# A change to a kernel

A Trainium2 kernel in Tile. Each change is traced through the code before it is run; then its result is given, and at the end why.

## The inputs

From the reference program:

~~~python
D_MODEL = 1024
BATCH = 1
SEQ = 256
DEPTH = 2
MEM_LEN = 256
CONV_WIDTH = 256
CONV_K = 3
RET_HEADS = 4
RET_QK_DIM = 64
RET_V_DIM = 128
RET_CHUNK = 128
RET_QK = RET_HEADS * RET_QK_DIM
RET_V = RET_HEADS * RET_V_DIM
ROPE_BASE = 10000.0
SG_GROUPS = 4
SG_GROUP_DIM = 64
SG_WIDTH = SG_GROUPS * SG_GROUP_DIM
SG_CHUNK = 128
N_BRANCH = 3
XA_HEADS = 4
XA_HEAD_DIM = D_MODEL // XA_HEADS
D_FF = -(-8 * D_MODEL // (3 * 256)) * 256
EPS = 1e-6
IN_WIDTHS = (CONV_WIDTH, CONV_WIDTH, CONV_WIDTH,
             RET_QK, RET_QK, RET_V, RET_V,
             2 * SG_WIDTH,
             N_BRANCH * D_MODEL)
IN_COLS = int(sum(IN_WIDTHS))
IN_SPLITS = [int(s) for s in np.cumsum(IN_WIDTHS)[:-1]]
kernel_name = "hybrid_conv_retention_sgu_xattn_block"
_drawn_inputs = setup_inputs
def setup_inputs(seed: int = 0) -> dict:
    key = jax.random.key(seed)
    ks = jax.random.split(key, 32)
    L = DEPTH
    f32 = jnp.float32
    def w(k, shape, fan_in):
        return jax.random.normal(k, shape, f32) * (fan_in ** -0.5)
    def gain(k, shape):
        return 1.0 + 0.02 * jax.random.normal(k, shape, f32)
    return {
        "x": jax.random.normal(ks[0], (BATCH, SEQ, D_MODEL), f32),
        "mem": jax.random.normal(ks[1], (BATCH, MEM_LEN, D_MODEL), f32),
        "norm_mix": gain(ks[2], (L, D_MODEL)),
        "w_in": w(ks[3], (L, D_MODEL, IN_COLS), D_MODEL),
        "conv_w": 0.5 * jax.random.normal(ks[4], (L, CONV_K, CONV_WIDTH), f32),
        "w_a_out": w(ks[5], (L, CONV_WIDTH, D_MODEL), CONV_WIDTH),
        "ret_gn": gain(ks[6], (L, RET_V)),
        "w_b_out": w(ks[7], (L, RET_V, D_MODEL), RET_V),
        "sg_ln": gain(ks[8], (L, SG_WIDTH)),
        "sg_w": w(ks[9], (L, SG_GROUPS, SG_CHUNK, SG_CHUNK), SG_CHUNK),
        "sg_b": 1.0 + 0.1 * jax.random.normal(ks[10], (L, SG_GROUPS, SG_CHUNK), f32),
        "w_c_out": w(ks[11], (L, SG_WIDTH, D_MODEL), SG_WIDTH),
        "w_o": w(ks[12], (L, D_MODEL, D_MODEL), D_MODEL),
        "norm_xa": gain(ks[13], (L, D_MODEL)),
        "norm_mem": gain(ks[14], (L, D_MODEL)),
        "xa_q": w(ks[15], (L, D_MODEL, D_MODEL), D_MODEL),
        "xa_k": w(ks[16], (L, D_MODEL, D_MODEL), D_MODEL),
        "xa_v": w(ks[17], (L, D_MODEL, D_MODEL), D_MODEL),
        "xa_o": w(ks[18], (L, D_MODEL, D_MODEL), D_MODEL),
        "norm_ffn": gain(ks[19], (L, D_MODEL)),
        "w1": w(ks[20], (L, D_MODEL, D_FF), D_MODEL),
        "w3": w(ks[21], (L, D_MODEL, D_FF), D_MODEL),
        "w2": w(ks[22], (L, D_FF, D_MODEL), D_FF),
        "final_norm": gain(ks[23], (D_MODEL,)),
    }
def setup_inputs(seed=0):
    import zlib
    import numpy as np
    out = dict(_drawn_inputs(seed))
    spreads = {}
    factors = {'ret_gn': 6.311,
     'sg_ln': 8.0,
     'norm_xa': 8.0,
     'norm_mem': 8.0,
     'norm_ffn': 3.065,
     'final_norm': 2.906}
    for name, (base, spread) in spreads.items():
        noise = np.random.default_rng([zlib.crc32(name.encode()), seed]).standard_normal(out[name].shape)
        drawn = base * np.exp(spread * noise) if base else spread * noise
        out[name] = __import__('jax').numpy.asarray(drawn.astype(out[name].dtype))
    for name, factor in factors.items():
        out[name] = (out[name] * factor).astype(out[name].dtype)
    return out
~~~

## The kernel

This version passes the check below.

~~~python
import math
from contextlib import ExitStack
import numpy as np
import concourse.bass as bass
import concourse.tile as tile
from concourse import mybir
from concourse.masks import make_identity
from concourse._compat import with_exitstack
F32 = mybir.dt.float32
F32R = mybir.dt.float32r
AF = mybir.ActivationFunctionType
ALU = mybir.AluOpType
AX = mybir.AxisListType
P = 128
D = 1024
S = 256
L = 2
KT = D // P
FF = 2816
FT = FF // P
EPS = 1e-6
TW = 1024
LAYER_COLS = 163840
NPAR = 48
WARM = 9
AHEAD = 1
IN = dict(ax=0, ac=256, ab=512, q=768, k=1024, v=1280, g=1792, z=2304, gates=2816)
class InOrder:
    def __init__(self, tc, engine):
        self.tc, self.engine, self.last = tc, engine, None
    def __getattr__(self, name):
        def issue(*args, **kwargs):
            ins = getattr(self.engine, name)(*args, **kwargs)
            ins = getattr(ins, "ins", ins)
            if self.last is not None:
                self.tc.add_manual_dep(
                    ins, self.last, mybir.DependencyInfo(mybir.DependencyClass.NoSync, mybir.DependencyReason.DATA),
                    reason="issue order")
            self.last = ins.name
            return ins
        return issue
@with_exitstack
def decoder_trunk(ctx: ExitStack, tc: tile.TileContext, a, out):
    nc = tc.nc
    V, A, G, T = nc.vector, nc.scalar, nc.gpsimd, InOrder(tc, nc.tensor)
    const = ctx.enter_context(tc.tile_pool(name="const", bufs=1))
    res = ctx.enter_context(tc.tile_pool(name="res", bufs=1))
    wts = ctx.enter_context(tc.tile_pool(name="wts", bufs=3))
    wrk = ctx.enter_context(tc.tile_pool(name="wrk", bufs=2))
    psm = ctx.enter_context(tc.tile_pool(name="psm", bufs=2, space=bass.MemoryType.PSUM))
    pss = ctx.enter_context(tc.tile_pool(name="pss", bufs=4, space=bass.MemoryType.PSUM))
    def tt(e, o, x, y, op):
        e.tensor_tensor(o, x, y, op=op)
    def f32(t):
        return t.bitcast(F32)
    def mid(t, n):
        return t.unsqueeze(1).broadcast_to([t.shape[0], n, t.shape[1]])
    ws = a["ws"]
    tiles = ws.shape[0]
    state = dict(pos=0, loaded=0)
    ready = []
    later = []
    def fetch():
        n = state["loaded"]
        if n == tiles:
            return
        state["loaded"] = n + 1
        raw = wts.tile([P, TW], F32, tag="raw", name=f"raw{n}", bufs=5)
        hi = wts.tile([P, TW], F32R, tag="hi", name=f"hi{n}", bufs=4)
        lo = wts.tile([P, TW], F32R, tag="lo", name=f"lo{n}", bufs=4)
        w = TW if n else TW // 2
        for c in range(0, TW, w):
            sl = slice(c, c + w)
            nc.sync.dma_start(raw[:, sl], ws[n, :, sl])
            A.activation(hi[:, sl], raw[:, sl], AF.Copy)
            tt(V, lo[:, sl], raw[:, sl], f32(hi[:, sl]), ALU.subtract)
        if n >= 4 and later:
            later.pop(0)()
        ready.append((hi, lo))
    def weights(cols):
        pos = state["pos"]
        while state["loaded"] <= min(pos // TW + AHEAD, tiles - 1):
            fetch()
        o = pos % TW
        state["pos"] = pos + cols
        hi, lo = ready[pos // TW]
        return hi[:, o:o + cols], lo[:, o:o + cols]
    def chunk_T(xs, kt, name, hooks=None, ps=None, ks=None):
        if ps is None:
            ps = psm.tile([P, 2, 2, S], F32, tag="mm", name=name)
        for k in ks or range(kt):
            if hooks and k in hooks:
                hooks[k]()
            wh, wl = weights(2 * P)
            x = xs(k)
            for i in range(2):
                c = slice(i * P, (i + 1) * P)
                T.matmul(ps[:, i].rearrange("p t s -> p (t s)"), wh[:, c], x.rearrange("p t s -> p (t s)"),
                         start=(k == 0), stop=False, skip_group_check=True)
                T.matmul(ps[:, i, 1], wl[:, c], x[:, 0], start=False, stop=(k == kt - 1), skip_group_check=True)
        return ps
    def chunk_N(xs, name, hooks=None, n=512):
        ps = psm.tile([P, 2, 512], F32, tag="mm", name=name)
        for k in range(KT):
            if hooks and k in hooks:
                hooks[k]()
            wh, wl = weights(n)
            x = xs(k)
            for b in range(2):
                sl = slice(b * P, (b + 1) * P)
                T.matmul(ps[:, b, 0:n], x[:, 1, sl], wh, start=(k == 0), stop=False)
                T.matmul(ps[:, b, 0:n], x[:, 0, sl], wh, start=False, stop=False)
                T.matmul(ps[:, b, 0:n], x[:, 0, sl], wl, start=False, stop=(k == KT - 1))
        return ps[:, :, 0:n]
    def chunk_y(xs, kt, name, n=2):
        ps = pss.tile([P, 2, S], F32, tag="sm", name=name)
        for k in range(kt):
            wh, wl = weights(n * P)
            x = xs(k)
            for i in range(n):
                c = slice(i * P, (i + 1) * P)
                T.matmul(ps[:, i], wh[:, c], x[:, 0], start=(k == 0 and i == 0), stop=False, skip_group_check=True)
                T.matmul(ps[:, i], wh[:, c], x[:, 1], start=False, stop=False, skip_group_check=True)
                T.matmul(ps[:, i], wl[:, c], x[:, 0], start=False, stop=(k == kt - 1 and i == n - 1),
                         skip_group_check=True)
        return ps
    def of(t, k0=0):
        return lambda k: t[:, k0 + k]
    def summed(ps):
        t = wrk.tile([P, 2, S], F32, tag="ev", name="ev", bufs=4)
        A.activation(t, ps[:, :, 1], AF.Copy)
        tt(V, t, ps[:, :, 0], t, ALU.add)
        return t
    def split(hl, x, scale=None):
        hi, lo = (hl[:, 0], hl[:, 1]) if len(hl.shape) == 3 else (hl[:, :, 0], hl[:, :, 1])
        if scale is None:
            A.activation(hi, x, AF.Copy)
            tt(V, lo, x, f32(hi), ALU.subtract)
        else:
            A.activation(hi, x, AF.Copy, scale=scale)
            V.scalar_tensor_tensor(lo, x, scale, f32(hi), ALU.mult, ALU.subtract)
    xT = res.tile([P, KT, S], F32, name="xT")
    xs = res.tile([P, KT, 2, S], F32R, name="xs")
    par = const.tile([P, L, NPAR], F32, name="par")
    A.dma_start(par, a["par"])
    ones = const.tile([P, P], F32, name="ones")
    V.memset(ones, 1.0)
    eps = const.tile([P, 1], F32, name="eps")
    V.memset(eps, EPS)
    A.activation(eps, eps, AF.Copy)
    warm = pss.tile([P, 512], F32, tag="sm", name="warm")
    for i in range(WARM):
        T.matmul(warm[:, 0:P], ones, ones, start=(i == 0), stop=(i == WARM - 1))
    ident = const.tile([P, P], F32, name="ident")
    make_identity(nc, ident)
    cs = const.tile([P, 2, 2, 64], F32, name="cs")
    dec = const.tile([P, 4, S], F32, name="dec")
    tril = const.tile([P, P], F32, name="tril")
    sgg = const.tile([P, L, 256], F32, name="sgg")
    gfin = const.tile([P, KT], F32, name="gfin")
    for t, n in ((cs, "cs"), (dec, "dec"), (tril, "tril"), (gfin, "gfin")):
        later.append(lambda t=t, n=n: nc.sync.dma_start(t, a[n]))
    later.append(lambda: nc.sync.dma_start(sgg, a["sgg"].partition_broadcast(P)))
    def param(l, name):
        o, n = dict(g_mix=(0, 8), g_xa=(8, 8), g_mem=(16, 8), g_ffn=(24, 8), gn=(32, 4),
                    conv=(36, 6), sgb=(42, 4))[name]
        return par[:, l, o:o + n]
    def add_squares(acc, x, first):
        sq = wrk.tile([P, 2, S], F32, tag="sq", name="sq", bufs=2)
        tt(G, sq, x, x, ALU.mult)
        if first:
            tt(G, acc, sq[:, 0], sq[:, 1], ALU.add)
        else:
            for i in range(2):
                tt(G, acc, acc, sq[:, i], ALU.add)
    def rstd_cols(accs, name):
        ps = pss.tile([P, 2], F32, tag="sm", name=f"{name}_ps")
        for i, acc in enumerate(accs):
            for b in range(2):
                T.matmul(ps[:, b:b + 1], acc[:, b * P:(b + 1) * P], ones[:, 0:1],
                         start=(i == 0 and b == 0), stop=(i == len(accs) - 1 and b == 1), skip_group_check=True)
        rn = wrk.tile([P, 4], F32, tag="rn", name=name, bufs=3)
        r, v = rn[:, 0:2], rn[:, 2:4]
        V.tensor_scalar(v, ps, 1.0 / D, EPS, ALU.mult, ALU.add)
        A.activation(r, v, AF.Sqrt)
        V.reciprocal(r, r)
        tt(V, v, v, r, ALU.mult)
        V.scalar_tensor_tensor(v, v, -0.5, r, ALU.mult, ALU.mult)
        V.scalar_tensor_tensor(r, v, 1.5, r, ALU.add, ALU.mult)
        return r
    def rows(rn, name):
        ps = pss.tile([P, S], F32, tag="sm", name=name)
        for b in range(2):
            T.transpose(ps[:, b * P:(b + 1) * P], rn[:, b:b + 1].broadcast_to([P, P]), ident)
        return ps
    def rows_kept(rn, name, rb=None):
        if rb is None:
            rb = wrk.tile([P, S], F32, tag="rb", name=name, bufs=2)
        A.activation(rb, rows(rn, f"{name}_ps"), AF.Copy)
        return rb
    def prepare(j, acc, gain):
        for n in (2 * j, 2 * j + 1):
            split(xs[:, n], xT[:, n], gain[:, n:n + 1])
        add_squares(acc, xT[:, 2 * j:2 * j + 2], j == 0)
    def new_acc(name):
        return wrk.tile([P, S], F32, tag="acc", name=name, bufs=2)
    def residual(ps, j):
        x = xT[:, 2 * j:2 * j + 2]
        tt(V, x, ps[:, :, 1], x, ALU.add)
        tt(V, x, ps[:, :, 0], x, ALU.add)
    def transposes(src, f, name):
        ps = pss.tile([P, 2, S], F32, tag="sm", name=f"{name}{f}")
        for i in range(2):
            for b in range(2):
                T.transpose(ps[:, i, b * P:(b + 1) * P], src[:, b, (f + i) * P:(f + i + 1) * P], ident)
        return ps
    acc = new_acc("acc0")
    for j in range(4):
        nc.sync.dma_start(xT[:, 2 * j:2 * j + 2], a["xT"][:, 2 * j:2 * j + 2])
        prepare(j, acc, param(0, "g_mix"))
        fetch()
    rm = const.tile([P, S], F32, name="rm")
    for l in range(L):
        mb = wrk.tile([P, 11, 512], F32, tag="B", name=f"mixb{l}", bufs=1)
        mm_ = wrk.tile([P, 8, 512], F32, tag="M", name=f"mixm{l}", bufs=1)
        mo = wrk.tile([P, 8, 2, S], F32R, tag="op", name=f"mo{l}", bufs=2)
        def pair(x):
            return x.rearrange("p b (h d) -> p b h d", h=8)
        qk = chunk_N(of(xs), f"qk{l}")
        nrm = {}
        def mix_cols():
            nrm["rn"] = rstd_cols([acc], f"rn_mix{l}")
        def mix_rows():
            nrm["rb"] = rows_kept(nrm["rn"], f"rb_mix{l}")
        vv = chunk_N(of(xs), f"v{l}", {2: mix_cols, 6: mix_rows})
        rn, rb = nrm["rn"], nrm["rb"]
        r2 = wrk.tile([P, S], F32, tag="r2", name=f"r2{l}", bufs=1)
        tt(G, r2, rb, rb, ALU.mult)
        t, ra, rbb = pair(mb[:, 0:2]), pair(mb[:, 2:4]), pair(mb[:, 4:6])
        for b in range(2):
            A.activation(t[:, b].rearrange("p h d -> p (h d)"), qk[:, b], AF.Copy, scale=rn[:, b:b + 1])
            tt(G, ra[:, b], t[:, b], mid(cs[:, b, 0], 8), ALU.mult)
            tt(G, rbb[:, b, :, 0:32], t[:, b, :, 32:64], mid(cs[:, b, 1, 0:32], 8), ALU.mult)
            tt(G, rbb[:, b, :, 32:64], t[:, b, :, 0:32], mid(cs[:, b, 1, 32:64], 8), ALU.mult)
            tt(G, ra[:, b], ra[:, b], rbb[:, b], ALU.add)
        vs = mm_[:, 0:2]
        for b in range(2):
            A.activation(vs[:, b], vv[:, b], AF.Copy, scale=rn[:, b:b + 1])
        zz = chunk_N(of(xs), f"z{l}")
        zt = mb[:, 8:10]
        for b in range(2):
            A.activation(zt[:, b], zz[:, b], AF.Gelu_apprx_tanh, scale=rn[:, b:b + 1])
        qkT = mb[:, 6:8].rearrange("p i (f s) -> p i f s", f=2)
        for i in range(2):
            A.activation(qkT[:, i], transposes(ra.rearrange("p b h d -> p b (h d)"), 2 * i, f"qkT{l}"), AF.Copy)
        wm = wrk.tile([P, 4, P], F32, tag="wm", name="wm", bufs=1)
        nc.sync.dma_start(wm, a["wsT"][:, l])
        tt(G, wm, wm, mid(tril, 4), ALU.mult)
        st6 = wrk.tile([P, 2, 6], F32, tag="st6", name="st6")
        mv2 = wrk.tile([P, 2, 2], F32, tag="mv2", name="mv2")
        for b in range(2):
            V.bn_stats(st6[:, b], zt[:, b, 256:512])
            V.bn_aggr(mv2[:, b], st6[:, b])
        rs2 = wrk.tile([P, 2], F32, tag="rs2", name="rs2")
        A.activation(rs2, mv2[:, :, 1], AF.Sqrt, bias=eps)
        V.reciprocal(rs2, rs2)
        vn = mm_[:, 7].rearrange("p (b d) -> p b d", b=2)
        for b in range(2):
            V.tensor_scalar(vn[:, b], zt[:, b, 256:512], mv2[:, b, 0:1], rs2[:, b:b + 1], ALU.subtract, ALU.mult)
        tt(G, vn, vn, mid(sgg[:, l], 2), ALU.mult)
        gg = chunk_N(of(xs), f"g{l}")
        sg = mm_[:, 5:7]
        for b in range(2):
            A.activation(sg[:, b], gg[:, b], AF.Silu, scale=rn[:, b:b + 1])
        scT = mm_[:, 2:5].rearrange("p i s -> p (i s)").rearrange("p (h s) -> p h s", h=4)
        for h in range(4):
            ps = pss.tile([P, 512], F32, tag="sm", name=f"sc{l}_{h}")
            r = slice(64 * (h % 2), 64 * (h % 2) + 64)
            hp = h // 2
            T.matmul(ps[:, 0:256], qkT[r, 1, hp, 0:P], qkT[r, 0, hp, :], start=True, stop=True)
            T.matmul(ps[:, 256:384], qkT[r, 1, hp, P:S], qkT[r, 0, hp, P:S], start=True, stop=True)
            tt(V, scT[:, h, 0:256], ps[:, 0:256], dec[:, h], ALU.mult)
            tt(V, scT[:, h, 256:384], ps[:, 256:384], dec[:, h, 0:P], ALU.mult)
        tx = summed(chunk_T(of(xs), KT, f"ax{l}"))
        vm = pss.tile([P, 4, 2, 64], F32, tag="sm", name=f"vm{l}")
        for g in range(4):
            T.matmul(vm[:, g], wm[:, g], vn[:, :, g * 64:(g + 1) * 64], start=True, stop=True)
        su = mb[:, 10].rearrange("p (b d) -> p b d", b=2)
        for g in range(4):
            sl = slice(g * 64, (g + 1) * 64)
            V.scalar_tensor_tensor(su[:, :, sl], vm[:, g], param(l, "sgb")[:, g:g + 1], zt[:, :, sl], ALU.add, ALU.mult)
        zp = wrk.tile([P, 2, S + 2], F32, tag="zp", name="zp", bufs=1)
        G.memset(zp[:, :, 0:2], 0.0)
        tt(G, tx, tx, mid(r2, 2), ALU.mult)
        tc_ = summed(chunk_T(of(xs), KT, f"ac{l}"))
        tt(G, zp[:, :, 2:], tc_, tx, ALU.mult)
        yc = mb[:, 5].rearrange("p (i s) -> p i s", i=2)
        cw = param(l, "conv")
        for i in range(2):
            V.tensor_scalar_mul(yc[:, i], zp[:, i, 2:], cw[:, 4 + i:5 + i])
            V.scalar_tensor_tensor(yc[:, i], zp[:, i, 1:S + 1], cw[:, 2 + i:3 + i], yc[:, i], ALU.mult, ALU.add)
            V.scalar_tensor_tensor(yc[:, i], zp[:, i, 0:S], cw[:, i:i + 1], yc[:, i], ALU.mult, ALU.add)
        rr = mb[:, 0:2].rearrange("p b (h d) -> p b h d", h=4)
        st8 = wrk.tile([P, 8, 6], F32, tag="st8", name="st8")
        mv8 = wrk.tile([P, 8, 2], F32, tag="mv8", name="mv8")
        rs8 = wrk.tile([P, 8], F32, tag="rs8", name="rs8")
        os_ = []
        for b in range(2):
            ps = pss.tile([P, 512], F32, tag="sm", name=f"o{l}_{b}")
            os_.append(ps)
            for h in range(4):
                hs = slice(h * P, (h + 1) * P)
                T.matmul(ps[:, hs], scT[:, h, b * P:(b + 1) * P], vs[:, 0, hs], start=True, stop=(b == 0))
                if b:
                    T.matmul(ps[:, hs], scT[:, h, 256:384], vs[:, 1, hs], start=False, stop=True)
            for h in range(4):
                V.bn_stats(st8[:, 4 * b + h], ps[:, h * P:(h + 1) * P])
                V.bn_aggr(mv8[:, 4 * b + h], st8[:, 4 * b + h])
        A.activation(rs8, mv8[:, :, 1], AF.Sqrt, bias=eps)
        V.reciprocal(rs8, rs8)
        for b in range(2):
            for h in range(4):
                i = 4 * b + h
                V.tensor_scalar(rr[:, b, h], os_[b][:, h * P:(h + 1) * P], mv8[:, i, 0:1], rs8[:, i:i + 1],
                                ALU.subtract, ALU.mult)
            rv = rr[:, b].rearrange("p h d -> p (h d)")
            tt(G, rv, rv, sg[:, b], ALU.mult)
        tb = summed(chunk_T(of(xs), KT, f"ab{l}"))
        tt(G, tb, tb, mid(rb, 2), ALU.mult)
        tt(G, yc, yc, tb, ALU.mult)
        split(mo[:, 0:2], yc)
        split(mo[:, 6:8], transposes(su, 0, f"suT{l}"))
        gs = wrk.tile([P, 24, S], F32, tag="A", name=f"gs{l}", bufs=1)
        for c in range(12):
            t = summed(chunk_T(of(xs), KT, f"gt{l}_{c}"))
            tt(V, t, t, mid(rb, 2), ALU.mult)
            A.activation(gs[:, 2 * c:2 * c + 2], t, AF.Sigmoid)
            if c == 2 and l == 0:
                macc = new_acc("macc")
                for j in range(4):
                    m2 = wrk.tile([P, 2, S], F32, tag="pp", name="m2", bufs=2)
                    nc.sync.dma_start(m2, a["memT"][:, 2 * j:2 * j + 2])
                    add_squares(macc, m2, j == 0)
            if c == 5 and l == 0:
                rm_n = rstd_cols([macc], "rm_n")
            if c == 6:
                if l == 0:
                    rows_kept(rm_n, "rm", rm)
                mmt = wrk.tile([P, KT, 2, S], F32R, tag="M", name=f"mmt{l}", bufs=1)
            if 6 <= c < 10:
                j = c - 6
                m2 = wrk.tile([P, 2, S], F32, tag="pp", name="m2", bufs=2)
                nc.sync.dma_start(m2, a["memT"][:, 2 * j:2 * j + 2])
                tt(G, m2, m2, mid(rm, 2), ALU.mult)
                for n in range(2):
                    split(mmt[:, 2 * j + n], m2[:, n], param(l, "g_mem")[:, 2 * j + n:2 * j + n + 1])
            if c == 1:
                for i in range(2):
                    ps = transposes(rr.rearrange("p b h d -> p b (h d)"), 2 * i, f"rT{l}")
                    for j in range(2):
                        f = 2 * i + j
                        split(mo[:, 2 + f], ps[:, j], param(l, "gn")[:, f:f + 1])
        mg = wrk.tile([P, 8, 2, S], F32R, tag="op", name=f"mg{l}", bufs=2)
        for c in range(4):
            ev = []
            for br, (k0, kn) in enumerate(((0, 2), (2, 4), (6, 2))):
                ps = chunk_y(of(mo, k0), kn, f"y{l}_{c}_{br}")
                e = wrk.tile([P, 2, S], F32, tag="ev", name="ye", bufs=4)
                tt(V, e, ps, gs[:, 8 * br + 2 * c: 8 * br + 2 * c + 2], ALU.mult)
                ev.append(e)
            tt(G, ev[0], ev[0], ev[1], ALU.add)
            tt(V, ev[0], ev[0], ev[2], ALU.add)
            split(mg[:, 2 * c:2 * c + 2], ev[0])
        kv = wrk.tile([P, 8, 2, S], F32R, tag="A", name=f"kT{l}", bufs=1)
        def keys(j, hooks=None):
            split(kv[:, 2 * j:2 * j + 2], summed(chunk_T(of(mmt), KT, f"k{l}_{j}", hooks=hooks)))
        keys(0)
        acc = new_acc(f"acc_xa{l}")
        for j in range(4):
            residual(chunk_T(of(mg), KT, f"wo{l}_{j}"), j)
            prepare(j, acc, param(l, "g_xa"))
        rs = wrk.tile([P, 2, 2], F32, tag="rs", name=f"rs{l}", bufs=1)
        def xa_cols():
            rn = rstd_cols([acc], f"rn_xa{l}")
            V.tensor_scalar_mul(rs[:, 0], rn, 1.0 / 16.0)
            V.tensor_scalar_mul(rs[:, 1], rn, -1.0 / 16.0)
        for j in range(1, 4):
            keys(j, {2: xa_cols} if j == 3 else None)
        qx = wrk.tile([P, 8, 2, S], F32R, tag="op", name=f"qx{l}", bufs=2)
        pt = wrk.tile([P, 8, 2, S], F32R, tag="op", name=f"pt{l}", bufs=2)
        vt = wrk.tile([P, 2, 2, D], F32R, tag="B", name=f"vt{l}", bufs=1)
        pps = {}
        def scores(h):
            ps = pss.tile([P, 2, S], F32, tag="sm", name=f"s{l}_{h}")
            for b in range(2):
                sl = slice(b * P, (b + 1) * P)
                for d in range(2):
                    n = 2 * h + d
                    T.matmul(ps[:, b], qx[:, n, 0, sl], kv[:, n, 0], start=(d == 0), stop=False)
                    T.matmul(ps[:, b], qx[:, n, 1, sl], kv[:, n, 0], start=False, stop=False)
                    T.matmul(ps[:, b], qx[:, n, 0, sl], kv[:, n, 1], start=False, stop=(d == 1))
            mx = wrk.tile([P, 2], F32, tag="mx", name="mx", bufs=4)
            V.reduce_max(mx, ps, axis=AX.X)
            tt(V, mx, mx, rs[:, 1], ALU.mult)
            pp = wrk.tile([P, 2, S], F32, tag="pp", name="pp", bufs=2)
            sm = wrk.tile([P, 2], F32, tag="sm2", name="sm2", bufs=4)
            for b in range(2):
                A.activation(pp[:, b], ps[:, b], AF.Exp, bias=mx[:, b:b + 1], scale=rs[:, 0, b:b + 1],
                             accum_out=sm[:, b:b + 1])
            V.reciprocal(sm, sm)
            for b in range(2):
                V.tensor_scalar_mul(pp[:, b], pp[:, b], sm[:, b:b + 1])
            pps[h] = pp
        def turned(h):
            split(pt[:, 2 * h:2 * h + 2], transposes(pps[h], 0, f"pT{l}_{h}"))
        def values(c, n, hooks):
            ps = chunk_N(of(mmt), f"xv{l}_{c}", hooks, n)
            A.activation(vt[:, :, 0, c:c + n], ps, AF.Copy)
            tt(V, vt[:, :, 1, c:c + n], ps, f32(vt[:, :, 0, c:c + n]), ALU.subtract)
        ox = wrk.tile([P, 8, 2, S], F32R, tag="op", name=f"ox{l}", bufs=2)
        def weighted(h):
            ps = pss.tile([P, 2, S], F32, tag="sm", name=f"av{l}_{h}")
            for d in range(2):
                ns = slice((2 * h + d) * P, (2 * h + d + 1) * P)
                for b in range(2):
                    m = 2 * h + b
                    T.matmul(ps[:, d], vt[:, b, 0, ns], pt[:, m, 0], start=(b == 0), stop=False)
                    T.matmul(ps[:, d], vt[:, b, 0, ns], pt[:, m, 1], start=False, stop=False)
                    T.matmul(ps[:, d], vt[:, b, 1, ns], pt[:, m, 0], start=False, stop=(b == 1))
            split(ox[:, 2 * h:2 * h + 2], ps)
        def at(**kw):
            fs = dict(s=scores, t=turned, w=weighted)
            return {int(k[1:]): (lambda f=fs[v[0]], h=int(v[1]): f(h)) for k, v in kw.items()}
        qhooks = [None, None, at(k4="s0"), at(k4="s1", k6="t0")]
        for j in range(4):
            split(qx[:, 2 * j:2 * j + 2], summed(chunk_T(of(xs), KT, f"q{l}_{j}", hooks=qhooks[j])))
        values(0, 512, at(k1="s2", k2="t1", k4="s3", k6="t2"))
        values(512, 256, at(k2="t3", k6="w0"))
        values(768, 256, at(k4="w1"))
        xo = [None, None]
        for c in range(2):
            weighted(2 + c)
            xo[c] = chunk_T(of(ox), KT, f"xo{l}_{c}", ks=range(0, 4))
        acc = new_acc(f"acc_ffn{l}")
        for j in range(4):
            if j < 2:
                ps = chunk_T(of(ox), KT, f"xo{l}_{j}", ps=xo[j], ks=range(4, KT))
            else:
                ps = chunk_T(of(ox), KT, f"xo{l}_{j}")
            residual(ps, j)
            prepare(j, acc, param(l, "g_ffn"))
        half = FT // 2
        a2 = [wrk.tile([P, half, 2, S], F32R, tag=t, name=f"a{t}{l}", bufs=1) for t in ("A", "B")]
        def hidden(k):
            return a2[k // half][:, k % half]
        def ffn_cols():
            nrm["rn"] = rstd_cols([acc], f"rn_ffn{l}")
        def ffn_rows():
            nrm["rb"] = rows_kept(nrm["rn"], f"rb_ffn{l}")
        def gated(t, c):
            tt(G, t, t, mid(nrm["rb"], 2), ALU.mult)
            A.activation(t[:, 0], t[:, 0], AF.Silu)
            tt(G, t[:, 0], t[:, 0], t[:, 1], ALU.mult)
            split(hidden(c), t[:, 0])
        hooks = {2: {0: ffn_cols}, 3: {0: ffn_rows}}
        ts = []
        part = [chunk_T(of(xs), KT, f"f{l}_{c}", ks=range(0, KT - 2)) for c in range(2)]
        for c in range(FT):
            if c < 2:
                ps = chunk_T(of(xs), KT, f"f{l}_{c}", ps=part[c], ks=range(KT - 2, KT))
            else:
                ps = chunk_T(of(xs), KT, f"f{l}_{c}", hooks=hooks.get(c))
            ts.append(summed(ps))
            if c >= 3:
                while len(ts) > 1:
                    gated(ts.pop(0), c - len(ts))
        gated(ts[0], FT - 1)
        acc = new_acc(f"acc_out{l}")
        if l + 1 < L:
            for j in range(4):
                residual(chunk_T(hidden, FT, f"w2{l}_{j}"), j)
                prepare(j, acc, param(l + 1, "g_mix"))
    for j in range(3):
        residual(chunk_T(hidden, FT, f"w2_{j}"), j)
        add_squares(acc, xT[:, 2 * j:2 * j + 2], j == 0)
    lastsq = wrk.tile([P, 2, S], F32, tag="sq", name="lastsq", bufs=2)
    table = wrk.tile([P, 1], F32, tag="table", name="table", bufs=1)
    A.activation(table, acc[:, 0:1], AF.Sqrt)
    for n in (6, 7):
        ps = chunk_y(hidden, FT, f"w2_{n}", 1)
        tt(V, xT[:, n], ps[:, 0], xT[:, n], ALU.add)
        tt(V, lastsq[:, n - 6], xT[:, n], xT[:, n], ALU.mult)
        if n == 6:
            tt(G, acc, acc, lastsq[:, 0], ALU.add)
            for m in range(7):
                V.tensor_scalar_mul(xT[:, m], xT[:, m], gfin[:, m:m + 1])
    rp = rows(rstd_cols([acc, lastsq[:, 1]], "rn_fin"), "rb_fin")
    for i, (n0, n1) in enumerate(((0, 1), (1, 3), (3, 5), (5, 7), (7, 8))):
        for n in range(n0, n1):
            if n < 7:
                tt(V, xT[:, n], xT[:, n], rp, ALU.mult)
            else:
                V.scalar_tensor_tensor(xT[:, n], xT[:, n], gfin[:, n:n + 1], rp, ALU.mult, ALU.mult)
        (nc.sync if i % 2 == 0 else A).dma_start(out[:, n0:n1], xT[:, n0:n1])
def _tables():
    f = np.float32
    half = 32
    inv = f(10000.0) ** (-np.arange(half, dtype=f) / f(half))
    ang = (np.arange(S, dtype=f)[:, None] * inv[None, :]).astype(f).astype(np.float64)
    c, s = np.cos(ang), np.sin(ang)
    cs = np.stack([np.concatenate([c, c], 1), np.concatenate([-s, s], 1)], 1).astype(f)
    cs = cs.reshape(2, P, 2, 64).transpose(1, 0, 2, 3)
    lg = np.log(1.0 - np.exp2(-5.0 - np.arange(4)))
    m, cc = np.arange(P)[:, None], np.arange(S)[None, :]
    d = np.where(cc >= m, np.exp(lg[:, None, None] * np.maximum(cc - m, 0)), 0.0) * 0.125
    dec = d.transpose(1, 0, 2).astype(f)
    tril = (np.arange(P)[None, :] >= np.arange(P)[:, None]).astype(f)
    return np.ascontiguousarray(cs), np.ascontiguousarray(dec), tril
def _rows(w, width):
    k, n = w.shape
    return w.reshape(k // P, P, n // width, width).transpose(1, 2, 0, 3).reshape(P, -1)
def _stream(x, l):
    w = x["w_in"][l]
    c = lambda n, m: w[:, IN[n]:IN[n] + m]
    parts = [_rows(c(n, 512), 512) for n in ("q", "v", "z", "g")]
    parts += [_rows(c(n, 256), 256) for n in ("ax", "ac", "ab")] + [_rows(c("gates", 3 * D), 256)]
    br = [_rows(x[n][l], 256).reshape(P, 4, -1) for n in ("w_a_out", "w_b_out", "w_c_out")]
    parts.append(np.concatenate(br, 2).reshape(P, -1))
    k = _rows(x["xa_k"][l], 256).reshape(P, 4, -1)
    o = _rows(x["xa_o"][l], 256).reshape(P, 8, -1)
    parts += [k[:, 0], _rows(x["w_o"][l], 256), k[:, 1:].reshape(P, -1), _rows(x["xa_q"][l], 256),
              _rows(x["xa_v"][l][:, :512], 512), _rows(x["xa_v"][l][:, 512:], 256), o[:, [0, 2, 1, 3, 4, 5, 6, 7]].reshape(P, -1)]
    w13 = np.stack([_rows(x[n][l], P).reshape(P, FT, KT, P) for n in ("w1", "w3")], 3)
    w13 = w13.reshape(P, FT, KT, 256)
    parts += [w13[:, :2, :KT - 2].reshape(P, -1), w13[:, :2, KT - 2:].reshape(P, -1), w13[:, 2:].reshape(P, -1)]
    w2 = x["w2"][l]
    parts += [_rows(w2, 256)] if l + 1 < L else [_rows(w2[:, :768], 256), _rows(w2[:, 768:], P)]
    s = np.concatenate(parts, 1)
    assert s.shape[1] == LAYER_COLS, s.shape
    return s.reshape(P, -1, TW).transpose(1, 0, 2)
def _cols(v):
    return v.reshape(L, -1, P).transpose(2, 0, 1)
def kernel(**inputs):
    import concourse.bacc as _bacc
    from concourse.bass_utils import run_bass_kernel_spmd as _run
    x = {n: np.asarray(v) for n, v in inputs.items()}
    cs, dec, tril = _tables()
    par = [_cols(x[n]) for n in ("norm_mix", "norm_xa", "norm_mem", "norm_ffn", "ret_gn")]
    par.append(_cols(x["conv_w"].reshape(L, -1)))
    par.append(x["sg_b"].transpose(2, 0, 1))
    par = np.concatenate(par, 2)
    par = np.concatenate([par, np.zeros((P, L, NPAR - par.shape[2]), np.float32)], 2)
    tok = lambda t: t[0].T.reshape(KT, P, S).transpose(1, 0, 2)
    arrays = {
        "ws": np.concatenate([_stream(x, l) for l in range(L)], 0),
        "xT": tok(x["x"]),
        "memT": tok(x["mem"]),
        "par": par,
        "gfin": x["final_norm"].reshape(KT, P).T,
        "cs": cs,
        "dec": dec,
        "tril": tril,
        "wsT": x["sg_w"].transpose(3, 0, 1, 2),
        "sgg": x["sg_ln"],
    }
    arrays = {n: np.ascontiguousarray(v) for n, v in arrays.items()}
    nc = _bacc.Bacc("TRN2", target_bir_lowering=False, num_devices=1)
    aps = {n: nc.dram_tensor(f"in_{n}", v.shape, mybir.dt.from_np(v.dtype), kind="ExternalInput").ap()
           for n, v in arrays.items()}
    out = nc.dram_tensor("out_0", (P, KT, S), F32, kind="ExternalOutput").ap()
    with tile.TileContext(nc, schedule_with_timeline_sim=True) as tc:
        decoder_trunk(tc, aps, out)
    r = _run(nc, [{f"in_{n}": v for n, v in arrays.items()}], core_ids=[0])
    o = r.results[0]["out_0"]
    return np.ascontiguousarray(o.transpose(1, 0, 2).reshape(D, S).T).reshape(1, S, D)
~~~

## The check

Each version is built for the chip and then run in the instruction-level simulator with its race detector on. The run must end, and the outputs must be finite and agree with the reference within bounds. A version can fail by a data race, a semaphore race, a deadlock, NaN or inf, wrong values, a read of memory that it has not written, or a refusal by the build. The simulator fills memory that was never written with NaN and refuses most reads of bytes that still belong to an earlier tile. Tile gives a tile its slot at its first write; tiles of one tag take their slots in the order in which the code first writes them, while other ready work may be reordered; a deadlock over slots is found when the kernel is built.

## Change 1, to the kernel above

~~~diff
--- before.py
+++ after.py
@@ -99,18 +99,25 @@
                          start=(k == 0), stop=False, skip_group_check=True)
                 T.matmul(ps[:, i, 1], wl[:, c], x[:, 0], start=False, stop=(k == kt - 1), skip_group_check=True)
         return ps
-    def chunk_N(xs, name, hooks=None, n=512):
+    def chunk_N(xs, name, hooks=None, n=512, kt=KT, tail=0):
         ps = psm.tile([P, 2, 512], F32, tag="mm", name=name)
-        for k in range(KT):
+        def add(k, b, wh, wl):
+            x, sl = xs(k), slice(b * P, (b + 1) * P)
+            T.matmul(ps[:, b, 0:n], x[:, 0, sl], wh, start=(k == 0), stop=False)
+            T.matmul(ps[:, b, 0:n], x[:, 1, sl], wh, start=False, stop=False)
+            T.matmul(ps[:, b, 0:n], x[:, 0, sl], wl, start=False, stop=(k == kt - 1))
+        for k in range(kt - tail):
             if hooks and k in hooks:
                 hooks[k]()
             wh, wl = weights(n)
-            x = xs(k)
-            for b in range(2):
-                sl = slice(b * P, (b + 1) * P)
-                T.matmul(ps[:, b, 0:n], x[:, 1, sl], wh, start=(k == 0), stop=False)
-                T.matmul(ps[:, b, 0:n], x[:, 0, sl], wh, start=False, stop=False)
-                T.matmul(ps[:, b, 0:n], x[:, 0, sl], wl, start=False, stop=(k == KT - 1))
+            for b in range(2):
+                add(k, b, wh, wl)
+        last = []
+        for b in range(2):
+            for i in range(tail):
+                if b == 0:
+                    last.append(weights(n))
+                add(kt - tail + i, b, *last[i])
         return ps[:, :, 0:n]
     def chunk_y(xs, kt, name, n=2):
         ps = pss.tile([P, 2, S], F32, tag="sm", name=name)
@@ -157,10 +164,11 @@
     dec = const.tile([P, 4, S], F32, name="dec")
     tril = const.tile([P, P], F32, name="tril")
     sgg = const.tile([P, L, 256], F32, name="sgg")
-    gfin = const.tile([P, KT], F32, name="gfin")
-    for t, n in ((cs, "cs"), (dec, "dec"), (tril, "tril"), (gfin, "gfin")):
+    gfin = const.tile([P, D], F32, name="gfin")
+    for t, n in ((cs, "cs"), (dec, "dec"), (tril, "tril")):
         later.append(lambda t=t, n=n: nc.sync.dma_start(t, a[n]))
-    later.append(lambda: nc.sync.dma_start(sgg, a["sgg"].partition_broadcast(P)))
+    for t, n in ((sgg, "sgg"), (gfin, "gfin")):
+        later.append(lambda t=t, n=n: nc.sync.dma_start(t, a[n].partition_broadcast(P)))
     def param(l, name):
         o, n = dict(g_mix=(0, 8), g_xa=(8, 8), g_mem=(16, 8), g_ffn=(24, 8), gn=(32, 4),
                     conv=(36, 6), sgb=(42, 4))[name]
@@ -463,6 +471,17 @@
             tt(G, t[:, 0], t[:, 0], t[:, 1], ALU.mult)
             split(hidden(c), t[:, 0])
         hooks = {2: {0: ffn_cols}, 3: {0: ffn_rows}}
+        if l + 1 == L:
+            xn = wrk.tile([P, 2, D], F32, tag="M", name="xn", bufs=1)
+            sq2 = wrk.tile([P, 512], F32, tag="zp", name="sq2", bufs=1)
+            def natural(b, h):
+                ps = pss.tile([P, 512], F32, tag="sm", name=f"xn{b}_{h}")
+                for i in range(4):
+                    T.transpose(ps[:, i * P:(i + 1) * P], xT[:, 4 * h + i, b * P:(b + 1) * P], ident)
+                A.activation(xn[:, b, 512 * h:512 * h + 512], ps, AF.Copy)
+            for b in range(2):
+                for h in range(2):
+                    hooks[5 + 3 * (2 * b + h)] = {0: lambda b=b, h=h: natural(b, h)}
         ts = []
         part = [chunk_T(of(xs), KT, f"f{l}_{c}", ks=range(0, KT - 2)) for c in range(2)]
         for c in range(FT):
@@ -475,33 +494,35 @@
                 while len(ts) > 1:
                     gated(ts.pop(0), c - len(ts))
         gated(ts[0], FT - 1)
-        acc = new_acc(f"acc_out{l}")
         if l + 1 < L:
+            acc = new_acc(f"acc_out{l}")
             for j in range(4):
                 residual(chunk_T(hidden, FT, f"w2{l}_{j}"), j)
                 prepare(j, acc, param(l + 1, "g_mix"))
-    for j in range(3):
-        residual(chunk_T(hidden, FT, f"w2_{j}"), j)
-        add_squares(acc, xT[:, 2 * j:2 * j + 2], j == 0)
-    lastsq = wrk.tile([P, 2, S], F32, tag="sq", name="lastsq", bufs=2)
-    table = wrk.tile([P, 1], F32, tag="table", name="table", bufs=1)
-    A.activation(table, acc[:, 0:1], AF.Sqrt)
-    for n in (6, 7):
-        ps = chunk_y(hidden, FT, f"w2_{n}", 1)
-        tt(V, xT[:, n], ps[:, 0], xT[:, n], ALU.add)
-        tt(V, lastsq[:, n - 6], xT[:, n], xT[:, n], ALU.mult)
-        if n == 6:
-            tt(G, acc, acc, lastsq[:, 0], ALU.add)
-            for m in range(7):
-                V.tensor_scalar_mul(xT[:, m], xT[:, m], gfin[:, m:m + 1])
-    rp = rows(rstd_cols([acc, lastsq[:, 1]], "rn_fin"), "rb_fin")
-    for i, (n0, n1) in enumerate(((0, 1), (1, 3), (3, 5), (5, 7), (7, 8))):
-        for n in range(n0, n1):
-            if n < 7:
-                tt(V, xT[:, n], xT[:, n], rp, ALU.mult)
-            else:
-                V.scalar_tensor_tensor(xT[:, n], xT[:, n], gfin[:, n:n + 1], rp, ALU.mult, ALU.mult)
-        (nc.sync if i % 2 == 0 else A).dma_start(out[:, n0:n1], xT[:, n0:n1])
+    ss = wrk.tile([P, 2, 2], F32, tag="ss", name="ss", bufs=1)
+    sv = wrk.tile([P, 2, 2], F32, tag="sv", name="sv", bufs=1)
+    A.activation(sv[:, 0], par[:, 0, 0:2], AF.Sqrt)
+    for c in range(2):
+        cl = slice(512 * c, 512 * c + 512)
+        ps = chunk_N(hidden, f"w2_{c}", n=512, kt=FT, tail=8 * c)
+        for b in range(2):
+            tt(V, xn[:, b, cl], ps[:, b], xn[:, b, cl], ALU.add)
+            A.activation(sq2, xn[:, b, cl], AF.Square, accum_out=ss[:, b, c:c + 1])
+            if c == 0:
+                tt(G, xn[:, b, cl], xn[:, b, cl], gfin[:, cl], ALU.mult)
+                continue
+            r, v = sv[:, b, 0:1], sv[:, b, 1:2]
+            tt(V, v, ss[:, b, 0:1], ss[:, b, 1:2], ALU.add)
+            V.tensor_scalar(v, v, 1.0 / D, EPS, ALU.mult, ALU.add)
+            A.activation(r, v, AF.Sqrt)
+            V.reciprocal(r, r)
+            tt(V, v, v, r, ALU.mult)
+            V.scalar_tensor_tensor(v, v, -0.5, r, ALU.mult, ALU.mult)
+            V.scalar_tensor_tensor(r, v, 1.5, r, ALU.add, ALU.mult)
+            A.activation(xn[:, b, 0:512], xn[:, b, 0:512], AF.Copy, scale=r)
+            A.dma_start(out[:, b, 0:512], xn[:, b, 0:512])
+            V.scalar_tensor_tensor(xn[:, b, cl], xn[:, b, cl], r, gfin[:, cl], ALU.mult, ALU.mult)
+            nc.sync.dma_start(out[:, b, cl], xn[:, b, cl])
 def _tables():
     f = np.float32
     half = 32
@@ -534,7 +555,7 @@
     w13 = w13.reshape(P, FT, KT, 256)
     parts += [w13[:, :2, :KT - 2].reshape(P, -1), w13[:, :2, KT - 2:].reshape(P, -1), w13[:, 2:].reshape(P, -1)]
     w2 = x["w2"][l]
-    parts += [_rows(w2, 256)] if l + 1 < L else [_rows(w2[:, :768], 256), _rows(w2[:, 768:], P)]
+    parts.append(_rows(w2, 256 if l + 1 < L else 512))
     s = np.concatenate(parts, 1)
     assert s.shape[1] == LAYER_COLS, s.shape
     return s.reshape(P, -1, TW).transpose(1, 0, 2)
@@ -556,7 +577,7 @@
         "xT": tok(x["x"]),
         "memT": tok(x["mem"]),
         "par": par,
-        "gfin": x["final_norm"].reshape(KT, P).T,
+        "gfin": x["final_norm"],
         "cs": cs,
         "dec": dec,
         "tril": tril,
@@ -567,9 +588,9 @@
     nc = _bacc.Bacc("TRN2", target_bir_lowering=False, num_devices=1)
     aps = {n: nc.dram_tensor(f"in_{n}", v.shape, mybir.dt.from_np(v.dtype), kind="ExternalInput").ap()
            for n, v in arrays.items()}
-    out = nc.dram_tensor("out_0", (P, KT, S), F32, kind="ExternalOutput").ap()
+    out = nc.dram_tensor("out_0", (P, 2, D), F32, kind="ExternalOutput").ap()
     with tile.TileContext(nc, schedule_with_timeline_sim=True) as tc:
         decoder_trunk(tc, aps, out)
     r = _run(nc, [{f"in_{n}": v for n, v in arrays.items()}], core_ids=[0])
     o = r.results[0]["out_0"]
-    return np.ascontiguousarray(o.transpose(1, 0, 2).reshape(D, S).T).reshape(1, S, D)
+    return np.ascontiguousarray(o.transpose(1, 0, 2)).reshape(1, S, D)
~~~

### Trace

1. The hunks, in order.
 - `chunk_N`: new `kt` and `tail`; the order of the three products changes; the last `tail` k-steps run b by b. It touches the psm "mm" tile (2 banks) and the hi/lo slots.
 - `gfin`: [P, KT] becomes [P, D], loaded by a broadcast DMA, now last in `later`.
 - Last layer: new `xn` (tag "M"), `sq2` (tag "zp"), and `natural` hooks at c = 5, 8, 11, 14 using pss "sm".
 - Tail: the transposed w2 path and "table" go; token-major w2, `ss`, `sv`, a row-wise norm and four output DMAs come in.
 - Host: w2 packed at width 512, `gfin` 1-D, output (P, 2, D).

2. `chunk_N` flags. Does the reordered product keep the accumulation? For k = 0, the hi product carries `start=(k == 0)`; the lo-x product and the lo-w product follow with start False. `ps[:, b, 0:n]` is one 2 KiB bank per b (512 fp32), so b = 1's start does not clear b = 0's bits: the Trainium skill's PSUM page confines a first matmul's clearing to the output's bank. The stop is at `k == kt - 1` for both paths. Old callers pass `hooks, n` in the same positions with tail 0; `range(kt)` covers all k and the second loop has zero trips. Sound.

3. Does the held tail exhaust the hi/lo slots? The w2 part of layer 1 is 22 × 1024 = 22528 columns, 22 tiles of 320, so it starts aligned at tile 298. With c = 0, k = 0..21 reads tiles 298..308. With c = 1, k = 0..13 reads 309..315 and the tail's k = 14..21 reads 316..319, two steps per tile. Four tiles are held and hi and lo have `bufs=4`. Fetching 319 happens at the first step on tile 318 and takes the slot of 315, whose last readers (k = 12, 13, both b) are already issued. `min(pos // TW + AHEAD, tiles - 1)` stops any fetch past 319. No cycle arises.

4. Packing. `_rows(w2, 512)` yields (P, chunk, k, 512), which matches c outer and k inner. Columns are still 22528, so the `LAYER_COLS` assertion holds. `hidden(k)` gives [P, 2, S]; the lhsT slice is [P, 128] and the rhs [P, 512]; the output is tokens by features, as `xn` expects.

5. `xn`. Who writes it before the first read? `natural(b, h)` transposes `xT[:, 4 * h + i, b * P:(b + 1) * P]` for i = 0..3 into one bank and copies 512 columns. Hooks at 5, 8, 11 and 14 give all (b, h) pairs, and all those c are at least 2, so `hooks.get(c)` sees them. `xT` has its last residual before the FFN, and nothing alters it afterwards in layer 1. Tag "M" was held by `mmt`, whose readers are the keys and values matmuls, issued earlier on PE. `sq2` needs 2048 bytes in the "zp" slot of 2064, and zp's readers are the conv steps. The bytes are written under these names first.

6. The norm. `sv[:, 0]` is first written by a square root of `norm_mix` gains near 1, so no NaN. `ss[:, b, 0]` and `ss[:, b, 1]` both come from `accum_out` of a Square over 512 columns before any gain is applied to that half: G's multiply follows A's read in program order and Tile tracks that WAR. The first half is scaled by gain, then r; the second by r and `gfin[:, cl]`. The Newton step is the old one. V takes only one PSUM operand in `tt(V, xn[:, b, cl], ps[:, b], xn[:, b, cl], ALU.add)`. GpSimd touches only SBUF. The output transpose(1, 0, 2) gives token b·128+p. Values agree.

7. `later`: five entries, popped at fetches n = 4..8: cs, dec, tril, sgg, gfin. `sgg` is loaded at n = 7, before the vn multiply after the z chunk (tiles 8 to 11). `gfin` arrives at n = 8, far before its use. Its 1-D broadcast yields [P, 1024], matching the tile.

8. Space: `gfin` grows from 32 to 4096 bytes per partition in a bufs=1 pool. Does the sum still fit? Per partition, in bytes, after the change.
 - const: par 384, ones 512, eps 4, ident 512, cs 1024, dec 4096, tril 512, sgg 2048, gfin 4096, rm 1024: 14212.
 - res: xT 8192, xs 16384: 24576.
 - wts: (5 + 4 + 4) × 4096 = 53248.
 - wrk, large: ev 8192, sq 4096, rb 2048, acc 2048, B 22528, M 16384, op 32768, A 24576, r2 1024, wm 2048, zp 2064, pp 4096: 121872.
 - wrk, small: rn 48, st6 96, mv2 32, rs2 16, st8 384, mv8 128, rs8 64, rs 16, mx 32, sm2 32, ss 16, sv 16: 880.
 - Total 14212 + 24576 + 53248 + 121872 + 880 = 214788, without any padding.

9. The limit. The Trainium skill's SBUF page gives 224 KiB active less 16 KiB of DMA-descriptor scratch, about 208 KiB, which is 212992 bytes. The old total is 214788 − 4064 − 32 + 4 = 210696, which fits with 2296 to spare; this agrees with the old kernel passing. The new one is 1796 bytes over. Can anything shrink to pay for it? Tag maxima: M is set by `mixm` and `mmt` at 16384, zp by `zp`, so `xn` and `sq2` neither add nor save. "sq" stays at two slots because `add_squares` still uses it. Only "table" (4 bytes) goes. "rn", "rb" and "acc" keep their counts through earlier layers. All four SBUF pools are entered on one ExitStack and live together, so no pool's bytes are reused by another. The excess stands, and padding would only add to it.

10. Weighing. Flags, slots, packing, layout and ordering all close. The only fault is the space total: it depends on no schedule and is met when pools are placed, before any instruction runs. The margin is small, and the page says "about" 208 KiB, so some doubt remains over the exact limit. The forecast is that the build refuses the kernel for lack of SBUF.

Verdict before the run: the build refuses it (chance of passing: 27 in 100).

### Result

The version was refused by the build.

~~~text
ValueError: Not enough space for pool "wrk" with 120.28125 kb per partition, max_allocated=0 in MemoryType.SB. There was 117.9375 kb per partition left
  Pool allocated at kernel.py:49
  line 593, in kernel: decoder_trunk(tc, aps, out)
~~~

## Trying a fix

Steps 8 and 9 found it: the [P, D] `gfin` fills `const`, leaving "wrk" 117.9375 kb of its 120.28125, 2400 bytes short. A repair must free that much; a tag "op" slot, idle once `pt` is read, holds `gfin` without growth.

~~~diff
--- before.py
+++ after.py
@@ -165,9 +165,7 @@
     tril = const.tile([P, P], F32, name="tril")
     sgg = const.tile([P, L, 256], F32, name="sgg")
-    gfin = const.tile([P, D], F32, name="gfin")
     for t, n in ((cs, "cs"), (dec, "dec"), (tril, "tril")):
         later.append(lambda t=t, n=n: nc.sync.dma_start(t, a[n]))
-    for t, n in ((sgg, "sgg"), (gfin, "gfin")):
-        later.append(lambda t=t, n=n: nc.sync.dma_start(t, a[n].partition_broadcast(P)))
+    later.append(lambda: nc.sync.dma_start(sgg, a["sgg"].partition_broadcast(P)))
     def param(l, name):
         o, n = dict(g_mix=(0, 8), g_xa=(8, 8), g_mem=(16, 8), g_ffn=(24, 8), gn=(32, 4),
@@ -473,4 +471,6 @@
         hooks = {2: {0: ffn_cols}, 3: {0: ffn_rows}}
         if l + 1 == L:
+            gfin = wrk.tile([P, D], F32, tag="op", name="gfin", bufs=2)
+            nc.sync.dma_start(gfin, a["gfin"].partition_broadcast(P))
             xn = wrk.tile([P, 2, D], F32, tag="M", name="xn", bufs=1)
             sq2 = wrk.tile([P, 512], F32, tag="zp", name="sq2", bufs=1)
~~~

`const` gives back 4096 bytes and the 16384-byte "op" slots do not grow, so 1696 bytes remain. `gfin` follows `ox` in its tag; `pt` has no reader after `weighted(3)`, and no later "op" tile displaces `gfin`, so no slot cycle appears. The remaining risk is a fault in the new token-major tail that the space refusal hid, since nothing has run yet. Its flags, held tiles and norm close on recount. Chance of passing: 88 in 100.

The patched version passed the check.

The pass confirms that the pools fit and that the new `chunk_N`, `natural` and row norm hold; the patched version was not run on a chip. The patch cures the shortage. It gives up the load of `gfin` in layer 0: the load now waits for a free "op" slot in the last layer. The run tests no hunk alone. The bytes of `dec`, also 4096 and last read by the score multiplies of the last layer, could be another place.

## Why change 1 failed

Pools open together must fit in SBUF side by side; the rule is the allocator's, as the message states it. Each tile counts rounded up to 32 bytes per partition, which reproduces the request for "wrk" exactly. Before the change a `gfin` of 32 bytes protected these lines: the same count leaves 1696 bytes spare, less than the 4064 that the wider tile adds.

On a chip. The build refuses this version, so no program exists and nothing reaches a chip.

The trace in hindsight. Steps 8 and 9 decided it, on the real cause. Step 9 is false in two numbers: "1796 bytes over" is 2400, and "2296 to spare" is 1696. The causes are the 32-byte rounding of the small tiles and `zp`, which step 8 leaves out with "without any padding", and a limit of about 212832 bytes that the message implies, 160 under 208 KiB; nothing printed explains those 160. Rounded, step 8's 214788 becomes 215232, of which wrk is 123168 instead of 122752. The result settles step 10's doubt over the exact limit. The refusal did not test the findings of steps 2 to 7. The patched version keeps the reordered `chunk_N`, the held tail, `natural` and the row norm unchanged, and they passed together; of step 7, only the load of `gfin` moved.

To carry over. When a change adds or widens a tile or raises its `bufs`, add up all the SBUF pools open at the same time. Count for each tag its number of slots times its largest tile, rounded up to 32 bytes per partition, and compare the sum with about 208 KiB. Here a spare of under 2 KiB could not take a 4 KiB tile.
